# A change to a kernel

A Trainium2 kernel in raw Bass. Each change is traced through the code before it is run; then its result is given, and at the end why.

## The inputs

From the reference program:

~~~python
D_MODEL = 1024
BATCH = 1
SEQ = 256
DEPTH = 2
N_MIXERS = 2
SB_HEADS = 16
SB_HEAD_DIM = D_MODEL // SB_HEADS
SB_BLOCK = 128
RET_HEADS = 4
RET_QK_DIM = D_MODEL // RET_HEADS
RET_V_DIM = 2 * D_MODEL // RET_HEADS
RET_CHUNK = 128
ROPE_BASE = 10000.0
MLP_HIDDEN = 4 * D_MODEL
RMS_EPS = 1e-6
GN_EPS = 1e-6
N_SB_LAYERS = (DEPTH + N_MIXERS - 1) // N_MIXERS
N_RET_LAYERS = DEPTH // N_MIXERS
F32 = jnp.float32
DEPTH_2 = 1
N_META = 16
BLOCK = 128
PAD = BLOCK - N_META
EPS = 1e-6
NEG_INF = -1e30
H_A = 8
DK_A = 128
DV_A = 128
CONV_K = 4
CHUNK = 64
H_B = 8
DH_B = 128
FORGET_BIAS = 2.0
N_KEYS = 128
N_EXPERTS = N_KEYS * N_KEYS
H_P = 8
D_QP = 256
TOPK = 16
PEER_BLOCK = 256
A_QK = H_A * DK_A
A_V = H_A * DV_A
B_W = H_B * DH_B
BRANCH_W = A_V
CONV_CH = 2 * A_QK + A_V
IN_SIZES = (CONV_CH, A_V, H_A, H_A, 3 * B_W, H_B, 2 * D_MODEL)
IN_COLS = 2 * A_QK + 2 * A_V + 2 * H_A + 3 * B_W + H_B + 2 * D_MODEL
_drawn_inputs = setup_inputs
def setup_inputs(seed=0):
    out = dict(first_inputs(seed))
    for name, value in second_inputs(seed + 1).items():
        if name != "x":
            out[name + "_2"] = value
    return out
def setup_inputs(seed=0):
    import zlib
    import numpy as np
    out = dict(_drawn_inputs(seed))
    spreads = {}
    factors = {'norm_mix_2': 4.606,
     'o_norm_a_2': 8.0,
     'q_norm_b_2': 8.0,
     'k_norm_b_2': 8.0,
     'f_bias_2': 4.861,
     'norm_ffn_2': 8.0,
     'peer_wq_2': 4.04,
     'peer_sub_keys_2': 3.98,
     'expert_u_2': 4.446,
     'expert_v_2': 4.003}
    for name, (base, spread) in spreads.items():
        noise = np.random.default_rng([zlib.crc32(name.encode()), seed]).standard_normal(out[name].shape)
        drawn = base * np.exp(spread * noise) if base else spread * noise
        out[name] = jnp.asarray(drawn.astype(out[name].dtype))
    for name, factor in factors.items():
        out[name] = (out[name] * factor).astype(out[name].dtype)
    return out
~~~

## The kernel

This version passes the check below. Parts that the changes do not touch are left out, as marked.

~~~python
from contextlib import ExitStack
import numpy as np
import concourse.bass as bass
from concourse import mybir
F32 = mybir.dt.float32
F32R = mybir.dt.float32r
I32 = mybir.dt.int32
U32 = mybir.dt.uint32
ALU = mybir.AluOpType
ACT = mybir.ActivationFunctionType
AX = mybir.AxisListType.X
P = 128
D = 1024
KD = D // P
S = 256
NT = S // P
META = 16
SM = META + S
# ... lines 19 to 21 left out
H2, DH = 8, 128
HG = 4
CONV_K = 4
CONV_CH = 3 * H2 * DH
KEYS, TOPK, PEER_H = 128, 16, 8
EPS = 1e-6
BANK = 512
# ... lines 29 to 31 left out
NUV = 16
EARLY = 9
AHEAD = 4
FIRST_ROWS = 4
APART = 2
UNITS = PEER_H * NT
GROUPS = [((0, 4), (4, 8), (8, 16))] + [((0, 8), (8, 16))] * (UNITS - 4) + [((0, 4), (4, 8), (8, 12), (12, 16))] * 2 + [((0, 4), (4, 8), (8, 10), (10, 12), (12, 14), (14, 15), (15, 16))]
NEG = -1.0e30
QUARTER = P // 4
COLS_W = BLK // KD
ROWS_K = BLK // BANK
LN_EXP = "natural_log_exp_and_others"
TILES = [(0, META), (META, P), (META + P, P)]
# ... lines 45 to 60 left out
    at = np.cumsum([0, CONV_CH, D, H2, H2, CONV_CH, H2, 2 * D])
# ... lines 62 to 77 left out
    where, at = {}, 0
# ... lines 79 to 88 left out
    before = (p < f)
# ... lines 90 to 112 left out
def vectors(a):
    conv = a["conv_w_2"][0].reshape(CONV_K, CONV_CH // P, P).transpose(2, 1, 0).reshape(P, -1)
# ... lines 115 to 123 left out
    rows = {"g_final": a["g_final"], "g_peer": a["norm_ffn_2"][0]}
# ... lines 125 to 129 left out
        self.sem, self.start, self.total = nc.alloc_semaphore(name), {}, 0
# ... lines 131 to 133 left out
    def at(self, stage, k):
        return self.start[stage] + k
class Steps:
    def __init__(self, nc, name):
        self.sem, self.n = nc.alloc_semaphore(name), 0
# ... lines 139 to 145 left out
COLS = (("mlp_up0", 16), ("ret_qk", 8), ("mlp_up1", 16), ("conv", 12), ("branch_b", 4), ("queries", 8))
STREAM = (("sb_v", 4), ("sb_qk", 8), ("sb_out", 4), ("mlp_up0", 16), ("mlp_down0", 16), ("ret_qk", 8), ("ret_vg", 16),
# ... lines 148 to 153 stand in the diff
TURNED = (("sb", 8), ("mlp0", 8), ("ret", 8), ("ret_out", 8), ("mlp1", 8), ("mixer", 8), ("peer", 8))
HALF_BLOCKS = [(name, s, sub) for name, n in (("fa_qkv", 12), ("delta_z", 4), ("gates", 8), ("branch_a", 4))
# ... lines 156 to 160 left out
FILL_AT = {(g, p): len(CONV_FILLS) + sum(len(x) for x in DELTA_POINTS[:g]) + i for g in range(2) for i, p in enumerate(DELTA_POINTS[g])}
# ... lines 162 to 168 left out
ROW_BUFFER, ROW_TURN, ROW_PRIOR = [], [], []
# ... lines 170 to 183 left out
class Program:
    def __init__(self, nc, ins, out, where):
        self.nc, self.ins, self.out, self.where = nc, ins, out, where
        self.pe, self.dve, self.act, self.pool, self.sp = nc.tensor, nc.vector, nc.scalar, nc.gpsimd, nc.sync
        self.memory()
        self.signals()
    def place(self, name, shape, dt=F32):
        n = 4 * int(np.prod(shape[1:]))
        t = self.nc.alloc_sbuf_tensor_at(name, shape, dt, offset=self.top)
        self.top += (n + 31) // 32 * 32
        self.most = max(self.most, self.top)
        return t
    def place_constants(self, group):
        t = self.place("sb_" + group, [P, self.ins["constants_" + group].shape[1]])
        for name, (rows, at, n) in self.where[group].items():
            self.C[name] = t[0:rows, at:at + n]
        return t
    def memory(self):
        nc = self.nc
        self.top = self.most = (nc.sbuf_base + 63) // 32 * 32
        self.C = {}
        self.psum = nc.alloc_psum_tensor("banks", [P, 8 * BANK], F32)
# ... lines 206 to 236 left out
        self.top = stage
# ... lines 238 to 244 left out
        self.top = stage
# ... lines 246 to 249 left out
        self.top = stage
# ... lines 251 to 256 left out
        self.top = after_always
        self.lam = self.place("lam", [P, 10, SM])
# ... lines 259 to 264 left out
        self.top = max(self.top, mlp_end)
        self.hg = self.place("h_gained", [P, NT, D])
        self.meta_rows = self.place("meta_normed", [META, D])
        self.top = delta
# ... lines 269 to 272 left out
        for old, new in (("dkb", "dM"), ("dgam", "dB")):
# ... lines 274 to 279 left out
            kept = self.place(old, [P, HG, SM])
            self.top = max(self.top, end)
            self.d_kb, self.d_gam = (kept, None) if old == "dkb" else (self.d_kb, kept)
        at = self.top
        self.d_states = self.place("dS", [P, 2, HG * P])
        self.top = at
# ... lines 286 to 290 left out
        self.d_ktail = self.place("dkt", [P, 3, HG * P])
        self.d_bv = self.place("dbv", [P, 3, HG * P])
        after_delta = self.top
        self.top = delta
        self.y = [self.place("gates0", [P, KD, S]), None]
        self.fa_x = self.place("fa_x", [P, 2, NT, SM])
        self.fa_p = self.place("fa_p", [P, 5, P])
        self.fa_v = self.place("fa_v", [P, 3, H2 * P])
        self.fa_stat = self.place("fa_stat", [P, H2, 3, NT])
        at = self.top
        self.fa_sq = self.place("fa_sq", [P, 2, H2, SM])
        after_sq, self.top = self.top, at
        self.branch = [[self.place(f"branch_{n}0", [P, KD, S], F32R) for n in ("hi", "lo")]]
        self.top = max(self.top, after_sq, after_delta)
        at = self.top
# ... lines 306 to 311 stand in the diff
        self.tokens = self.place("tokens", [P, NT, D])
        self.scores = self.place("key_scores", [P, NT, 2 * PEER_H * KEYS])
        self.queries = self.place("queries", [P, 2, 2, S])
        self.pick_from = self.place("pick_from", [P, 2 * KEYS])
        rest = self.top
        self.pick_rest = self.place("pick_rest", [P, 2 * KEYS])
        self.top = rest
# ... lines 319 to 330 left out
        self.index = self.place("index", [P, UNITS, TOPK], I32)
# ... lines 332 to 336 left out
        self.top = slots
# ... lines 338 to 341 left out
        self.top = after_h
# ... lines 343 to 345 left out
    def signals(self):
# ... lines 347 to 362 left out
        self.st, at = {}, 0
# ... lines 364 to 397 left out
        self.h_normed, self.tokens_ready = nc.alloc_semaphore("h_normed"), nc.alloc_semaphore("tokens_ready")
# ... lines 399 to 408 left out
        (self.sb_log, self.sb_kept, self.sb_capped, self.sb_out_hi) = (
            nc.alloc_semaphore("sb_" + n) for n in ("log_made", "kept", "capped", "out_hi"))
# ... lines 411 to 420 left out
        (self.small_hi_made, self.small_lo_made, self.small_done, self.lam_exp_b, self.lam_exp_a, self.lam_y, self.lam_soft,
         self.lam_cum, self.lam_eg, self.lam_tail, self.lam_ready, self.tok_turned, self.tok_ready) = (
            nc.alloc_semaphore(n) for n in (
                "small_hi", "small_lo", "small_rows", "lam_exp_b", "lam_exp_a", "lam_y", "lam_soft", "lam_cum", "lam_eg",
                "lam_tail", "lam_ready", "tok_turned", "tok_ready"))
        self.conv_silu = nc.alloc_semaphore("conv_silu")
        self.conv_moved = nc.alloc_semaphore("conv_padded")
        self.rms_sq, self.rms_sums, self.rms_read, self.rms_ready, self.rms_scaled = (
            s(n) for n in ("rms_squares", "rms_sums", "rms_read", "rms_roots", "rms_scaled"))
        for name, squares, n in (("conv", 8, 8), ("outs", 2, 12)):
            self.rms_sq.plan(name, squares)
            for signal in (self.rms_sums, self.rms_read, self.rms_ready, self.rms_scaled):
# ... lines 433 to 439 stand in the diff
        for group in range(2):
            for n, k in names.items():
                self.d[n].plan(group, k)
        self.first_query = len(HALF_BLOCKS) // 2 + 1
        self.half_made, self.fill_moved = nc.alloc_semaphore("halves_made"), nc.alloc_semaphore("half_blocks_moved")
        self.z_gated = nc.alloc_semaphore("z_gated")
        self.fa_turned, self.fa_gain = nc.alloc_semaphore("fa_v_turned"), nc.alloc_semaphore("fa_gain")
        self.fa_v_put = nc.alloc_semaphore("fa_v_put")
        self.branch_hi = nc.alloc_semaphore("branch_hi_made")
        self.branch_lo = nc.alloc_semaphore("branch_lo_made")
        self.y_gated, self.merged = nc.alloc_semaphore("branches_gated"), nc.alloc_semaphore("branches_added")
        self.merged_hi = nc.alloc_semaphore("merged_hi")
        self.v_in = [nc.alloc_semaphore(f"last_v_landed{j}") for j in range(APART)]
        self.first_half = len(HALF_BLOCKS) // 2 + 2
        self.keyed, self.scored = nc.alloc_semaphore("key_products"), nc.alloc_semaphore("key_scores_moved")
        self.uv_in = [nc.alloc_semaphore(f"uv_landed{j}") for j in range(NUV)]
        (self.indexed, self.neg_top, self.gate_exp, self.dots, self.gelu, self.coefs, self.diags, self.added, self.final) = (
            nc.alloc_semaphore(n) for n in ("indices", "neg_top", "gate_exp", "dots", "gelu", "coefs", "diagonals", "rows_added",
# ... lines 458 to 460 left out
    def bank(self, b, width=BANK):
        return self.psum[:, b * BANK:b * BANK + width]
    def banks(self, first, n, width=BANK):
        return self.psum[:, first * BANK:(first + n) * BANK].rearrange("p (b n) -> p b n", b=n)[:, :, 0:width]
    def sync_blocks(self):
        w, own = self.ins["weights"], N_BLOCKS - AHEAD
        for b in range(own):
            if b == own - 1:
                self.sp.wait_ge(self.rows_done.sem, self.rows_done.at("mix_out", 4))
                self.sync_ahead(own)
# ... lines 471 to 476 stand in the diff
    def sync_ahead(self, b):
        j = b - (N_BLOCKS - AHEAD)
        self.sp.dma_start(self.ahead[j][:, :], self.ins["weights"][b]).then_inc(self.ahead_full[j], 16)
# ... lines 480 to 484 left out
    def scalar_split(self, b):
# ... lines 486 to 492 left out
        for p in range(PARTS):
            f = slice(p * n, (p + 1) * n)
            self.act.activation(self.w_hi[b % SLOTS][:, f], raw[:, f], ACT.Copy).then_inc(self.hi_made, 1)
    def vector_split(self, b, parts=range(PARTS)):
# ... lines 497 to 499 left out
        for p in parts:
            f = slice(p * n, (p + 1) * n)
            self.dve.wait_ge(self.hi_made, PARTS * b + p + 1)
            self.dve.tensor_tensor(self.w_lo[b % SLOTS][:, f], self.landing(b)[0][:, f], self.w_hi[b % SLOTS][:, f],
                                   ALU.subtract).then_inc(self.lo_made, 1)
    def gpsimd_split(self, b, p):
# ... lines 506 to 509 left out
        self.pool.tensor_tensor(self.w_lo[b % SLOTS][:, f], self.landing(b)[0][:, f], self.w_hi[b % SLOTS][:, f],
                                ALU.subtract).then_inc(self.lo_made, 1)
# ... lines 512 to 1095 left out
    def scalar_retention(self):
# ... lines 1097 to 1100 left out
        for hd in range(RET_H):
            for gate, dst, func, put in ((0, self.ret_v, ACT.Copy, self.ret_v_put), (1, self.ret_g, ACT.Silu, self.ret_g_put)):
# ... lines 1103 to 1106 left out
                for t in range(NT):
                    act.activation(dst[:, t, self.head_columns(hd)], self.bank(4 + 2 * gate + t), func,
                                   scale=self.rstd[:, t:t + 1]).then_inc(put, 1)
# ... lines 1110 to 1285 left out
        for name, roots, sums, made in (("mixer", self.mixer_root, self.mixer_sum, self.mixer_sums), ("final", self.rstd, self.final_sum, self.final_sums)):
# ... lines 1287 to 1319 left out
        for _ in range(n):
            self.pe.matmul(self.bank(bank, 3 * P), self.C["ones"][:, :], self.t_now[:, 0:3 * P], start=True, stop=True)
    def scalar_mixer_norm(self):
        self.act.wait_ge(self.turned.sem, self.turned.at("mixer", 4))
        self.act.activation(self.junk_a[:, 0:S], self.bank(2, S), ACT.Copy).then_inc(self.roots_moved.sem, 1)
        for k in range(KD):
            self.act.wait_ge(self.pieces_scaled, k + 2)
            self.act.activation(self.x[0][:, k, META:SM], self.piece_scaled(k), ACT.Copy).then_inc(self.turned_hi.sem, 1)
    def vector_mixer_norm(self):
        dve = self.dve
        dve.wait_ge(self.turned_hi.sem, self.turned_hi.at("mixer", 1))
        dve.tensor_tensor(self.x[1][:, :, 0:META], self.meta_scaled(), self.x[0][:, :, 0:META], ALU.subtract).then_inc(self.turned_lo.sem, 1)
        dve.wait_ge(self.small_hi_made, 1)
        dve.tensor_tensor(self.small[1][:, :, :], self.C["small"].rearrange("p (k n) -> p k n", k=KD), self.small[0][:, :, :],
                          ALU.subtract).then_inc(self.small_lo_made, 1)
        dve.wait_ge(self.turned_lo.sem, self.turned_lo.at("mixer", 1))
        dve.wait_ge(self.roots_moved.sem, self.roots_moved.at("mixer", 1))
        for k in range(KD + 1):
# ... lines 1338 to 1342 left out
            if k:
                dve.wait_ge(self.turned_hi.sem, self.turned_hi.at("mixer", k + 1))
                dve.tensor_tensor(self.x[1][:, k - 1, META:SM], self.piece_scaled(k - 1), self.x[0][:, k - 1, META:SM],
                                  ALU.subtract).then_inc(self.turned_lo.sem, 1)
        self.vector_split(self.st["mlp_down1"].first + self.st["mlp_down1"].n - 1 + SLOTS)
        for t in range(NT):
            dve.wait_ge(self.rooted.sem, self.rooted.at("final", t + 1))
# ... lines 1350 to 1360 stand in the diff
    def small_rows(self, g):
        return self.bank(6, SM)[32 * g:32 * g + H2, :]
    def tensor_small(self):
        pe = self.pe
        pe.wait_ge(self.small_lo_made, 1)
        for k in range(KD):
            mm = self.product(self.bank(6, SM)[0:SMALL_W, :], [y[:, k, :] for y in self.small], [y[:, k, :] for y in self.x],
                              k == 0, k == KD - 1)
        mm.then_inc(self.small_done, 1)
    def scalar_lam(self, i):
        act, row = self.act, self.row
        if i == 0:
            act.preload_act_table_set(LN_EXP)
            act.wait_ge(self.small_done, 1)
            act.activation(row("u"), self.small_rows(0), ACT.Exp, scale=-1.0).then_inc(self.lam_exp_b, 1)
            act.activation(self.stat[0:H2, 0:1], self.C["a_log"][:, :], ACT.Exp).then_inc(self.lam_exp_a, 1)
        elif i == 2:
            act.wait_ge(self.lam_cum, 1)
            act.activation(row("eG"), row("G"), ACT.Exp).then_inc(self.lam_eg, 1)
            for c, n in TILES:
                act.activation(row("tail")[:, c:c + n], row("G")[:, c:c + n], ACT.Exp, scale=-1.0,
                               bias=row("G")[:, c + n - 1:c + n]).then_inc(self.lam_tail, 1)
# ... lines 1383 to 1406 left out
                scan = dve.tensor_tensor_scan(row("G")[:, c:c + n], ones[:, 0:n], row("g")[:, c:c + n], 0.0, ALU.mult, ALU.add)
# ... lines 1408 to 1416 left out
            step.of(dve.scalar_tensor_tensor(row("nbe"), row("beta"), -1.0, row("eG"), ALU.mult, ALU.mult))
# ... lines 1418 to 1422 left out
            dve.tensor_tensor_scan(row("ncum"), row("u"), row("t"), 0.0, ALU.mult, ALU.add).then_inc(self.lam_ready, 1)
# ... lines 1424 to 1437 left out
    def token_scalar(self, t, j, h):
        o = (4 * t + j) * H2 + h
        return self.tok[0:TILES[t][1], o:o + 1]
# ... lines 1441 to 1453 left out
        act.activation(squares, squares, ACT.Exp, scale=-0.5).then_inc(self.rms_ready.sem, 1)
# ... lines 1455 to 1461 left out
                pe.wait_ge(self.freed_a.sem, self.freed_a.at("conv", s - 2))
# ... lines 1463 to 1474 left out
            pe.wait_ge(self.rms_sq.sem, self.rms_sq.at("conv", c + 1))
            if c < 3:
                pe.wait_ge(self.freed_a.sem, self.freed_a.at("conv", st.n - 2 + c))
            else:
                pe.wait_ge(self.rms_read.sem, self.rms_read.at("conv", c - 2))
# ... lines 1480 to 1482 left out
        pe.wait_ge(self.rms_read.sem, self.rms_read.at("conv", 8))
# ... lines 1484 to 1493 left out
                act.wait_ge(self.cols_done_v.sem, self.cols_done_v.at("conv", s - 3))
# ... lines 1495 to 1514 left out
        act.wait_ge(self.cols_done_v.sem, self.cols_done_v.at("conv", s + 1))
# ... lines 1516 to 1524 left out
            dve.wait_ge(self.freed_a.sem, self.freed_a.at("conv", s + 1))
# ... lines 1526 to 1545 left out
            dve.wait_ge(self.rms_ready.sem, self.rms_ready.at("conv", c + 1))
# ... lines 1547 to 1550 left out
    def each(self, constant, n, at=0):
# ... lines 1552 to 1565 left out
        return sum(len(self.active(l)) for l in range(1, lvl)) + self.active(lvl).index(t) + 1
# ... lines 1567 to 1589 left out
    def scalar_fill(self, i):
        act = self.act
# ... lines 1592 to 1597 stand in the diff
            act.activation(self.spent(0)[:, c // HG, c % HG, :], self.bank(FILL_BANK, S), ACT.Silu).then_inc(self.fill_moved, 1)
        else:
            act.activation(self.y[c // KD][:, c % KD, :], self.bank(FILL_BANK, S), ACT.Copy if c // KD else ACT.Sigmoid).then_inc(self.fill_moved, 1)
# ... lines 1601 to 1607 left out
        if (group, point) in FILL_AT:
# ... lines 1609 to 1613 left out
    def tensor_delta(self, group):
        pe, C, d = self.pe, self.C, self.d
        q, k, v = self.group_qkv(group)
        def wait(name, n):
# ... lines 1618 to 1634 stand in the diff
            tile = slice(c, c + n)
            kk, qk, kt, vt = (self.bank(b)[0:n, :] for b in range(4))
            if t:
                wait("prod_used", t)
            for hh in range(HG):
                mm = pe.matmul(kk[:, hh * n:(hh + 1) * n], k[:, hh, tile], self.d_kb[:, hh, tile], start=True, stop=True)
                if t:
                    mm = pe.matmul(qk[:, hh * n:(hh + 1) * n], k[:, hh, tile], q[:, hh, tile], start=True, stop=True)
            mm.then_inc(d["prod"].sem, 1)
            if t:
                wait("turn_used", t)
# ... lines 1646 to 1648 left out
            mm.then_inc(d["turn"].sem, 1)
            fill(3 + t)
            wait("masked", t + 1)
# ... lines 1652 to 1657 left out
        wait("A", 3)
        for lvl in range(1, 7):
            for t in self.active(lvl):
# ... lines 1661 to 1663 left out
                if lvl > 1:
                    wait("T", self.level_count(lvl - 1, t))
                else:
                    wait("T0", t + 1)
# ... lines 1668 to 1694 left out
        H = [slice(hh * P, (hh + 1) * P) for hh in range(HG)]
        for t, (c, n) in enumerate(TILES):
# ... lines 1697 to 1699 left out
            if t:
                ks = self.bank(0)
# ... lines 1702 to 1704 left out
                mm.then_inc(d["ks"].sem, 1)
                fill(19 + 2 * t)
                wait("rhs", t)
# ... lines 1708 to 1713 left out
            wait("vn", t + 1)
            if t < 2:
# ... lines 1716 to 1718 left out
                mm.then_inc(d["sp"].sem, 1)
# ... lines 1720 to 1730 left out
    def scalar_delta(self, group):
# ... lines 1732 to 1735 left out
        for c, n in TILES:
            act.wait_ge(d["rows_used"].sem, d["rows_used"].at(group, 1))
            act.activation(self.d_gam[0:n, :, c:c + n], self.d_gam[0:n, :, c:c + n], ACT.Exp).then_inc(d["gam"].sem, 1)
        fill(1)
        fill(2)
        for t, (c, n) in enumerate(TILES):
# ... lines 1742 to 1749 stand in the diff
            act.activation(self.of("dA", t), self.bank(4 + t)[0:n, 0:HG * n].rearrange("p (h n) -> p h n", h=HG),
                           ACT.Copy).then_inc(d["A"].sem, 1)
        fill(6)
        fill(7)
        for lvl in range(1, 7):
            for t in self.active(lvl):
                n, i, whole = TILES[t][1], self.level_count(lvl, t), self.whole(lvl, t)
                rows, cols = (P // 2, P // 2) if whole else (n, n)
                act.wait_ge(d["M"].sem, d["M"].at(group, i))
                act.activation(self.of("dM", t)[0:rows, :, 0:n // 2],
                               self.level_bank(t, 0)[0:rows, 0:HG * n // 2].rearrange("p (h n) -> p h n", h=HG), ACT.Copy)
                act.activation(self.of("dT", t)[0:rows, :, 0:cols],
                               self.level_bank(t, 1)[0:rows, 0:HG * cols].rearrange("p (h n) -> p h n", h=HG),
                               ACT.Copy).then_inc(d["M1"].sem, 1)
            fill(6 + 2 * lvl)
            fill(7 + 2 * lvl)
        for t, (c, n) in enumerate(TILES):
# ... lines 1767 to 1771 left out
            act.activation(self.d_vn[0:n, :], self.bank(1)[0:n, :], ACT.Copy).then_inc(d["vn"].sem, 1)
            fill(20 + 2 * t)
        fill(25)
    def vector_delta(self, group):
        dve, d, step = self.dve, self.d, self.v_step
        q, k, v = self.group_qkv(group)
        last = self.d_last
        def wait(name, n):
# ... lines 1780 to 1791 stand in the diff
        if group == 0:
# ... lines 1793 to 1802 stand in the diff
        fill(2)
        dve.wait_ge(step.sem, step.n)
        for t, (c, n) in enumerate(TILES):
# ... lines 1806 to 1808 left out
            wait("prod", t + 1)
            wait("gam", t + 1)
            first = dve.tensor_tensor(at, kk[:, 0:HG * n].rearrange("p (h n) -> p h n", h=HG), self.d_gam[0:n, :, tile], ALU.mult)
            if t == 0:
                first.then_inc(d["prod_used"].sem, 1)
                wait("prod_used", 1)
# ... lines 1815 to 1817 left out
            dve.tensor_tensor(at, at, self.each("earlier", n), ALU.mult).then_inc(d["masked"].sem, 1)
            if t:
                x = self.d_attn[:, t - 1, :].rearrange("p (h n) -> p h n", h=HG)
                dve.tensor_tensor(x, qk[:, :].rearrange("p (h n) -> p h n", h=HG), self.d_gam[0:n, :, tile],
                                  ALU.mult).then_inc(d["prod_used"].sem, 1)
                wait("prod_used", t + 1)
                dve.tensor_tensor(x, x, self.each("not_later", P), ALU.mult).then_inc(d["attn"].sem, 1)
            fill(3 + t)
            wait("masked", t + 1)
            step.of(dve.tensor_tensor(self.of("dTT", t), at, self.each("next", n), ALU.mult))
            dve.wait_ge(step.sem, step.n)
            dve.tensor_tensor(self.of("dTT", t), self.each("ident", n), self.of("dTT", t), ALU.subtract).then_inc(d["T0"].sem, 1)
        fill(6)
        fill(7)
        for lvl in range(1, 7):
            fill(6 + 2 * lvl)
            for t in self.active(lvl):
# ... lines 1835 to 1838 left out
                wait("Z", i)
                wait(*(("T", self.level_count(lvl - 1, t)) if lvl > 1 else ("T0", t + 1)))
                dve.tensor_tensor(tt, tt, pzt, ALU.subtract).then_inc(d["T"].sem, 1)
            fill(7 + 2 * lvl)
        H = [slice(hh * P, (hh + 1) * P) for hh in range(HG)]
        for t, (c, n) in enumerate(TILES):
            St, new = self.d_states[:, 1 - t % 2, :], self.d_states[:, t % 2, :]
            if t:
                ks = self.bank(0)
# ... lines 1848 to 1854 stand in the diff
            ps = self.bank(2)
            if t == 0:
                wait("sp", 1)
# ... lines 1858 to 1860 left out
            if t == 1:
                wait("sp", 2)
                wait("state", 1)
                for hh in range(HG):
                    x = dve.scalar_tensor_tensor(new[:, H[hh]], St[:, H[hh]], last[:, hh, t:t + 1], ps[:, H[hh]], ALU.mult, ALU.add)
# ... lines 1866 to 1868 left out
            wait("po", t)
# ... lines 1870 to 1872 left out
    def gpsimd_delta(self, group):
        pool, d, step = self.pool, self.d, self.g_step
        def wait(name, n):
            pool.wait_ge(d[name].sem, d[name].at(group, n))
        wait("prod_used", 3)
        for lvl in range(1, 7):
            for t in self.active(lvl):
# ... lines 1880 to 1882 left out
                if lvl > 1:
                    wait("M", self.level_count(lvl - 1, t))
                else:
                    wait("A", t + 1)
# ... lines 1887 to 1893 left out
    def tensor_outs(self):
# ... lines 1895 to 1899 left out
        for t, (c, n) in enumerate(TILES):
            for half in range(2):
                ps = self.bank(j)[0:n, :]
                for hh in range(4):
                    tr = pe.transpose(ps[:, hh * P:(hh + 1) * P], v[:, 4 * half + hh, c:c + n], C["ident"][:, :])
                tr.then_inc(self.fa_turned, 1)
                j += 1
        self.tensor_fill(BETWEEN_FILLS[0])
        pe.wait_ge(self.fa_v_put, 6)
        for c in range(12):
            pe.wait_ge(self.rms_sq.sem, self.rms_sq.at("outs", 1 if c < 4 else 2))
            if c >= 3:
                pe.wait_ge(self.rms_read.sem, self.rms_read.at("outs", c - 2))
            self.tensor_sums(self.out_squares(c)[0], c, self.out_squares(c)[1])
# ... lines 1914 to 1931 left out
    def scalar_branch_hi(self, c):
        heads = slice(2 * c, 2 * c + 2)
        self.act.wait_ge(self.rms_scaled.sem, self.rms_scaled.at("outs", 8 + c + 1))
        self.act.activation(self.branch[0][0][:, heads, :], self.delta_outputs()[:, heads, :], ACT.Copy).then_inc(self.branch_hi, 1)
    def vector_branch_lo(self, c):
        heads = slice(2 * c, 2 * c + 2)
        self.dve.wait_ge(self.branch_hi, c + 1)
        self.dve.tensor_tensor(self.branch[0][1][:, heads, :], self.delta_outputs()[:, heads, :], self.branch[0][0][:, heads, :],
                               ALU.subtract).then_inc(self.branch_lo, 1)
    def vector_outs(self):
# ... lines 1942 to 1947 left out
        j = 0
        for t, (c, n) in enumerate(TILES):
            for half in range(2):
                dve.wait_ge(self.fa_turned, j + 1)
                dve.tensor_copy(self.fa_v[0:n, t, half * 512:half * 512 + 512], self.bank(j)[0:n, :]).then_inc(self.fa_v_put, 1)
                j += 1
        self.vector_fill(BETWEEN_FILLS[0])
        dve.wait_ge(self.fa_gain, 1)
        for c in range(12):
# ... lines 1957 to 1960 left out
            dve.scalar_tensor_tensor(x, x, gain, self.out_squares(c)[0], ALU.mult, ALU.mult).then_inc(self.rms_scaled.sem, 1)
# ... lines 1962 to 1968 left out
            if c in (3, 6, 10):
                self.vector_fill(self.OUT_FILLS[{3: 3, 6: 7, 10: 10}[c]])
        for c in range(2, 4):
            self.vector_branch_lo(c)
    def tensor_forgetting(self):
        pe, C = self.pe, self.C
        q, k = self.fa_qkv[:, 0:H2, :], self.fa_qkv[:, H2:2 * H2, :]
# ... lines 1976 to 1981 stand in the diff
                    pe.wait_ge(*self.attended("shifted", "fa", i - 1))
# ... lines 1983 to 1985 left out
                for t in range(NT):
                    mm = self.tensor_pick(self.fa_scores(i, t), "ncum", i, t, META + P * (t + 1), start=False)
# ... lines 1988 to 1991 left out
            if h >= 0:
                pe.wait_ge(*self.attended("weights", "fa", h + 1))
                if h:
                    pe.wait_ge(*self.attended("outputs", "fa", h))
                for t in range(NT):
                    for j in range(t + 2):
                        n = TILES[j][1]
                        mm = pe.matmul(self.fa_values(t, 1), self.fa_v[0:n, j, h * P:(h + 1) * P], self.fa_p[0:n, 2 * t + j, :],
                                       start=(j == 0), stop=(j == t + 1))
                mm.then_inc(self.attention["values"].sem, 1)
            if 1 <= i <= H2:
                if i == 1:
# ... lines 2004 to 2006 left out
            if 0 <= h < H2:
# ... lines 2008 to 2010 left out
                for t in range(NT):
                    for j in range(t + 2):
                        c, n = TILES[j]
# ... lines 2014 to 2026 left out
    def fa_values(self, t, tiles):
        return self.bank(6)[:, t * P:(t + tiles) * P]
    def scalar_forgetting(self):
        act, fs = self.act, self.fa_stat
        for i in range(H2 + 3):
# ... lines 2032 to 2038 left out
            if h >= 0:
                act.wait_ge(*self.attended("outputs", "fa", h + 1))
                act.activation(self.branch[1][0][:, h, 0:S], self.spent(1)[:, h // HG, h % HG, :], ACT.Copy).then_inc(self.branch_hi, 1)
# ... lines 2042 to 2130 left out
    def tensor_experts(self):
# ... lines 2132 to 2185 left out
        for n in range(FIRST_ROWS, UNITS * TOPK):
# ... lines 2187 to 2189 left out
    def scored_at(self, s, t):
        return (t + 3 if s == 0 else NT * (s + 1) + t + 1)
    def tensor_row(self, n):
        pe, u, k = self.pe, n // TOPK, n % TOPK
        t = u % NT
        if n == UNITS * TOPK - 1:
            pe.wait_ge(self.diags, n + 1)
        elif k % 2 == 0:
            pe.wait_ge(self.diags, n + 1 + int(k < TOPK - 2 or u < UNITS - 1))
        if n >= UNITS * TOPK - APART:
            pe.wait_ge(self.v_in[n - (UNITS * TOPK - APART)], 16)
        for half in range(2):
            f = slice(D + half * BANK, D + (half + 1) * BANK)
            mm = pe.matmul(self.bank(2 * t + half), self.diag[:, k, :], self.uv[ROW_BUFFER[n]][:, f],
                           start=(u < NT and k == 0), stop=(u >= UNITS - NT and k == TOPK - 1), skip_group_check=True)
            if n == UNITS * TOPK - 1 and half == 0:
# ... lines 2206 to 2209 left out
    def scalar_experts(self):
        act, st = self.act, self.st["queries"]
        self.scalar_squares("peer", self.tokens[:, 1, :])
        def scored(s):
            act.wait_ge(self.keyed, s + 2)
            for t in range(NT):
                act.wait_ge(self.rooted.sem, self.rooted.at("peer", t + 1))
                act.activation(self.scores[:, t, s * 2 * KEYS:(s + 1) * 2 * KEYS], self.bank(SCORE_BANK[s])[:, t * 2 * KEYS:(t + 1) * 2 * KEYS],
                               ACT.Copy, scale=self.rstd[:, t:t + 1]).then_inc(self.scored, 1)
        def first_scored(j, t):
            act.wait_ge(self.keyed, j + 1)
            act.wait_ge(self.rooted.sem, self.rooted.at("peer", t + 1))
            act.activation(self.scores[:, t, j * KEYS:(j + 1) * KEYS], self.bank(SCORE_BANK[j])[:, t * KEYS:(t + 1) * KEYS], ACT.Copy,
                           scale=self.rstd[:, t:t + 1]).then_inc(self.scored, 1)
        for s in range(st.n):
# ... lines 2225 to 2227 left out
            act.activation(self.queries[:, s % 2, 1, :], self.query_bank(s, 1), ACT.Copy).then_inc(self.freed_a.sem, 1)
# ... lines 2229 to 2255 left out
        act.wait_ge(self.coefs, sum(len(x) for x in GROUPS[:u]) + g + 1)
# ... lines 2257 to 2365 left out
    def vector_dots(self, u, k0, k1):
        dve, t = self.dve, u % NT
        for k in range(k0, k1):
            n = u * TOPK + k
            rows = self.uv[ROW_BUFFER[n]][:, 0:D]
# ... lines 2371 to 2379 left out
        dve.wait_ge(self.gelu, sum(len(x) for x in GROUPS[:u]) + g + 1)
# ... lines 2381 to 2410 left out
    def sync_program(self):
        sp = self.sp
        sp.dma_start(self.h[:, :, :], self.ins["x"].rearrange("o (t p) d -> p (o t) d", p=P)).then_inc(self.x_landed, 16)
        self.sync_blocks()
        rows = self.out.rearrange("o (t p) d -> t p (o d)", p=P)
# ... lines 2416 to 2431 left out
        for group in range(2):
# ... lines 2433 to 2452 left out
        for group in range(2):
# ... lines 2454 to 2475 left out
        for group in range(2):
# ... lines 2477 to 2482 left out
    def gpsimd_program(self):
# ... lines 2484 to 2487 left out
        self.gpsimd_retention()
        self.gpsimd_meta()
        self.gpsimd_between()
        for group in range(2):
            self.gpsimd_delta(group)
        self.gpsimd_experts()
    def build(self):
        self.sync_program()
        self.tensor_program()
# ... lines 2497 to 2510 left out
    for group, names in groups.items():
# ... lines 2512 to 2524 left out
~~~

## The check

Each version is built for the chip and then run in the instruction-level simulator with its race detector on. The run must end, and the outputs must be finite and agree with the reference within bounds. A version can fail by a data race, a semaphore race, a deadlock, NaN or inf, wrong values, a read of memory that it has not written, or a refusal by the build. The simulator fills memory that was never written with NaN and refuses most reads of bytes that still belong to an earlier tile.

## Change 1, to the kernel above

~~~diff
--- before.py
+++ after.py
@@ -148,6 +148,8 @@
           ("ret_out", 8), ("mlp_up1", 16), ("mlp_down1", 16), ("conv", 12), ("fa_qkv", 12), ("delta_z", 4),
           ("gates", 8), ("branch_a", 4), ("branch_b", 4), ("mix_out", 4), ("queries", 8))
 N_BLOCKS = sum(n for _, n in STREAM)
+CONV_AT = sum(n for _, n in STREAM[:10])
+SPREAD_AT = (CONV_AT + 9, CONV_AT + 12 + 8)
 HALVES = {"sb_v": 2, "sb_out": 2, "mlp_down0": 2, "ret_out": 2, "mlp_down1": 2, "mix_out": 2}
 SQUARES = (("sb", 1, 1), ("mlp0", 1, 1), ("ret", 1, 1), ("mlp1", 1, 1), ("meta", 1, 0), ("peer", 1, 1))
 ROOTS = (("sb", 2), ("ret", 2), ("meta", 1), ("mixer", 2), ("final", 2), ("peer", 2))
@@ -306,6 +308,9 @@
         self.branch.append([self.place(f"branch_{n}1", [P, KD, SM], F32R) for n in ("hi", "lo")])
         self.top = at
         self.fa_qkv = self.place("fa_qkv", [P, 3 * H2, SM])
+        at = self.top
+        self.d_rows = self.place("drows", [P, HG, 2, SM])
+        self.top = at
         self.y[0], self.y[1] = self.place("gates_a", [P, KD, S]), self.y[0]
         self.top = before_mixer
         self.t_peer = self.place_constants("peer")
@@ -433,7 +438,7 @@
                 signal.plan(name, n)
         self.gates_b = nc.alloc_semaphore("second_gates")
         self.rows_spread = nc.alloc_semaphore("rows_spread")
-        names = {"rows": 3, "rows_used": 3, "gam": 3, "prod": 3, "prod_used": 3, "turn": 3, "turn_used": 3, "masked": 3, "attn": 2,
+        names = {"rows_used": 3, "gam": 3, "prod": 3, "prod_used": 3, "turn": 3, "turn_used": 3, "masked": 3, "attn": 2,
                  "back": 3, "A": 3, "T0": 3, "B": 13, "M": 15, "M1": 15, "Z": 15, "T": 15, "ks": 2,
                  "rhs": 2, "pv": 3, "vn": 3, "sp": 2, "po": 2, "state": 2, "out": 2}
         self.d = {n: s("d_" + n) for n in names}
@@ -471,6 +476,8 @@
                 self.sync_ahead(own + 1)
             if b >= SLOTS:
                 self.sp.wait_ge(self.lo_made, PARTS * (b - SLOTS + 1))
+            if b in SPREAD_AT:
+                self.sync_spread(SPREAD_AT.index(b))
             self.sp.dma_start(self.raw[b % SLOTS][:, :], w[b]).then_inc(self.block_full[b % SLOTS], 16)
         self.sync_ahead(own + 2)
         self.sync_ahead(own + 3)
@@ -1350,11 +1357,26 @@
             dve.tensor_scalar(self.h[:, t, :], self.hg[:, t, :], self.rstd[:, t:t + 1], None, ALU.mult).then_inc(self.h_normed, 1)
     def row(self, name):
         return self.lam[0:H2, self.LAM.index(name), :]
-    LAM = ("beta", "G", "nbe", "tail", "eG", "ncum", "y", "t", "u", "g")
+    LAM = ("nbe", "tail", "beta", "G", "eG", "ncum", "y", "t", "u", "g")
+    SPREAD = 16 * 2 * HG
+    def sync_spread(self, group):
+        sp, beta, eg, kept = self.sp, self.LAM.index("beta"), self.LAM.index("eG"), self.LAM.index("ncum") + 1
+        if group == 0:
+            sp.wait_ge(self.lam_ready, 1)
+            sp.wait_ge(self.lam_eg, 1)
+            sp.wait_ge(self.h_normed, NT)
+        else:
+            sp.wait_ge(self.d["rows_used"].sem, self.d["rows_used"].at(0, 3))
+        for hh in range(HG):
+            h = group * HG + hh
+            sp.dma_start(self.d_rows[:, hh], self.lam[h:h + 1, None, beta:beta + 2, :].to_broadcast([1, P, 2, SM])).then_inc(self.rows_spread, 16)
+            sp.dma_start(self.lam[:, kept + hh, :], self.lam[h:h + 1, None, eg, :].to_broadcast([1, P, SM])).then_inc(self.rows_spread, 16)
+    def rows_landed(self, group):
+        return self.rows_spread, 16 + (group + 1) * self.SPREAD
     def scalar_spread(self):
+        at = self.LAM.index("ncum")
         self.act.wait_ge(self.lam_ready, 1)
-        for j in range(1, 4):
-            self.act.dma_start(self.lam[j * QUARTER:j * QUARTER + H2, 0:6, :], self.lam[0:H2, 0:6, :]).then_inc(self.rows_spread, 16)
+        self.act.dma_start(self.lam[QUARTER:QUARTER + H2, at, :], self.lam[0:H2, at, :]).then_inc(self.rows_spread, 16)
     def tensor_pick(self, out, name, h, quarter, width, start=True):
         at = slice(quarter * QUARTER, quarter * QUARTER + H2)
         return self.pe.matmul(out, self.C["pick"][at, h * P:(h + 1) * P], self.lam[at, self.LAM.index(name), 0:width], start=start, stop=True)
@@ -1592,6 +1614,8 @@
         name, s, sub, b = self.fill(i)
         c = 2 * s + sub
         act.wait_ge(*self.fill_made(i))
+        if name == "gates" and c == 0:
+            act.wait_ge(self.d["rows_used"].sem, self.d["rows_used"].at(1, 3))
         if name == "fa_qkv":
             act.activation(self.fa_qkv[:, c, :], self.bank(FILL_BANK, SM), ACT.Copy).then_inc(self.fill_moved, 1)
         elif name == "delta_z":
@@ -1618,17 +1642,9 @@
             pe.wait_ge(d[name].sem, d[name].at(group, n))
         def fill(point):
             self.fill_point(self.tensor_fill, group, point)
-        if group == 0:
-            pe.wait_ge(self.rows_spread, 16 * 3)
-        for j, name in enumerate(("G", "beta", "eG")):
-            if j:
-                wait("rows_used", j)
-            for hh in range(HG):
-                h = group * HG + hh
-                mm = self.tensor_pick(self.bank(hh, SM), name, h, hh, SM)
-            mm.then_inc(d["rows"].sem, 1)
+        for j in range(3):
             fill(j)
-        wait("rows_used", 3)
+        wait("rows_used", 2)
         if group == 0:
             pe.wait_ge(self.conv_silu, self.st["conv"].n)
         for t, (c, n) in enumerate(TILES):
@@ -1742,8 +1758,8 @@
             act.wait_ge(d["turn"].sem, d["turn"].at(group, t + 1))
             for hh in range(HG):
                 h, f = group * HG + hh, slice(hh * P, (hh + 1) * P)
-                act.activation(self.d_ktail[0:n, t, f], self.bank(2)[0:n, f], ACT.Copy, scale=self.token_scalar(t, 3, h))
-                made = act.activation(self.d_bv[0:n, t, f], self.bank(3)[0:n, f], ACT.Copy, scale=self.token_scalar(t, 0, h))
+                act.activation(self.d_ktail[0:n, t, f], self.bank(2)[0:n, f], ACT.Copy, scale=self.token_scalar(t, 1, h))
+                made = act.activation(self.d_bv[0:n, t, f], self.bank(3)[0:n, f], ACT.Copy, scale=self.token_scalar(t, 2, h))
             made.then_inc(d["turn_used"].sem, 1)
             fill(3 + t)
             act.wait_ge(d["back"].sem, d["back"].at(group, t + 1))
@@ -1780,12 +1796,12 @@
             dve.wait_ge(d[name].sem, d[name].at(group, n))
         def fill(point):
             self.fill_point(self.vector_fill, group, point)
-        rows = self.banks(0, HG, SM)
-        wait("rows", 1)
+        beta, rows = self.d_rows[:, :, 0, :], self.lam[:, self.LAM.index("ncum") + 1:, :]
+        dve.wait_ge(*self.rows_landed(group))
         for t, (c, n) in enumerate(TILES):
             for hh in range(HG):
-                g = dve.tensor_scalar(self.d_gam[0:n, hh, c:c + n], self.bank(hh)[0:n, c:c + n],
-                                      self.token_scalar(t, 1, group * HG + hh), 0.0, ALU.subtract, ALU.min)
+                g = dve.tensor_scalar(self.d_gam[0:n, hh, c:c + n], self.d_rows[0:n, hh, 1, c:c + n],
+                                      self.token_scalar(t, 3, group * HG + hh), 0.0, ALU.subtract, ALU.min)
                 if (t, hh) != (2, HG - 1):
                     step.of(g)
         g.then_inc(d["rows_used"].sem, 1)
@@ -1793,10 +1809,8 @@
             for i in CONV_FILLS:
                 self.vector_fill(i)
         fill(0)
-        wait("rows", 2)
-        dve.tensor_tensor(self.d_kb[:, :, :], k, rows, ALU.mult).then_inc(d["rows_used"].sem, 1)
+        dve.tensor_tensor(self.d_kb[:, :, :], k, beta, ALU.mult).then_inc(d["rows_used"].sem, 1)
         fill(1)
-        wait("rows", 3)
         for t, (c, n) in enumerate(TILES):
             step.of(dve.tensor_copy(last[:, :, t:t + 1], rows[:, :, c + n - 1:c + n]))
         dve.tensor_tensor(self.d_qe[:, :, :], q[:, :, META:SM], rows[:, :, META:SM], ALU.mult).then_inc(d["rows_used"].sem, 1)
@@ -1848,7 +1862,7 @@
                 wait("ks", t)
                 wait("turn_used", 3)
                 for hh in range(HG):
-                    x = dve.scalar_tensor_tensor(self.d_rhs[:, H[hh]], ks[:, H[hh]], self.token_scalar(t, 2, group * HG + hh),
+                    x = dve.scalar_tensor_tensor(self.d_rhs[:, H[hh]], ks[:, H[hh]], self.token_scalar(t, 0, group * HG + hh),
                                                  self.d_bv[:, t, H[hh]], ALU.mult, ALU.add)
                 x.then_inc(d["rhs"].sem, 1)
                 fill(19 + 2 * t)
@@ -1976,6 +1990,7 @@
         for i in range(H2 + 2):
             if i < H2:
                 if i == 0:
+                    pe.wait_ge(*self.rows_landed(1))
                     pe.wait_ge(self.rms_read.sem, self.rms_read.at("outs", 12))
                     pe.wait_ge(self.rms_scaled.sem, self.rms_scaled.at("outs", 8))
                 if i >= 2:
~~~

### Trace

1. The diff in order.
   - `CONV_AT` and `SPREAD_AT` are added. They are stream positions for SP.
   - `d_rows` `[P,4,2,272]` is placed after `fa_qkv`, sharing its start with `gates_a`.
   - `d["rows"]` is dropped.
   - `sync_blocks` calls `sync_spread`.
   - `LAM` is reordered. `sync_spread` and `rows_landed` are new, and `scalar_spread` shrinks to one DMA of row `ncum`.
   - `scalar_fill` gains a wait before the first `gates` half.
   - PE loses the pick matmuls and waits for `rows_used` 2 instead of 3.
   - The `token_scalar` columns become 3→1, 0→2, 1→3 and 2→0.
   - DVE reads SBUF rows instead of banks 0 to 3.
   - `tensor_forgetting` waits for `rows_landed(1)`.

2. Stream positions. The first ten entries give 4+8+4+16+16+8+16+8+16+16 = 112. `SPREAD_AT` is then (121, 132): conv block 9 and `fa_qkv` block 8.

3. `d_rows` size. It takes 4·2·272·4 = 8704 B per partition, against 8192 B for `gates_a`. The growth is 512 B at that point and the full total cannot be formed. `fa_qkv` ends where `d_rows` begins, so the `fa_qkv` fills do not touch it.

4. Can the first spread land on live data? Its address was free at gate time, but it is now written during conv. `sp.wait_ge(self.h_normed, NT)` covers the DVE reads of `hg`. `lam_ready` follows the small rows, and so follows the mixer norm. The rest of the address plan is left out.

5. Does the first spread lock SP? SP holds block 121 until `lam_ready`, `lam_eg` and `h_normed`. `h_normed` comes after DVE splits block 111+SLOTS, which is at most 120 for SLOTS up to 9. The steps at which lam pieces sit inside conv are left out. A piece placed after the split of block 121 would lock, but no printed line puts one there.

6. The second spread waits for `rows_used` at (0,3), value 3. DVE gives this after `fill(1)` of group 0, following the conv fills. Block 132 carries halves 16 and 17, while those early fills are few. Group 0 needs block 132 only after many of its own fills. The lists are partly hidden, but no cycle is visible.

7. Semaphore counts. ACT adds 16. Group 0 adds 8 DMAs · 16 = 128, so its target is 144. Group 1's target is 16+256 = 272. Can group 1 increments fill the 144? They are issued after `rows_used` 3, which DVE raises only after passing 144. Each target equals the whole sum possible at that time, so a partial DMA cannot be mistaken for a complete one.

8. Source rows. `beta` is index 2, so `beta:beta+2` takes beta and G. `eG` is 4. Destinations are rows 6 to 9 (`y`, `t`, `u`, `g`), exactly four in a `[P,10,SM]` tensor. The last printed reader of `u` and `t` is the `ncum` scan, which raises `lam_ready`. Group 1 reads partitions 4 to 7 of rows 2 to 4, which group 0 never overwrites. `eG` is covered by `lam_eg`. The source repeats through a zero step inside one partition; the Trainium skill's DMA page allows a source to repeat. The destination takes partitions from dim 0, so both sides are lawful. The leading size-1 dim on the source is a shape difference for which no refusing rule is printed.

9. `ncum` for forgetting. `tensor_pick(..., "ncum", i, t, ...)` uses quarters 0 and 1. Quarter 1, partitions 32 to 39, is written by ACT's DMA. The 272 wait includes that 16. Rows in quarters 2 and 3 were used only by the removed picks.

10. Token columns. New `LAM` starts nbe, tail, beta, G. Tail is 1, beta 2, G 3 and nbe 0, matching all four edited calls. The code that turns the rows is left out; it must follow `LAM` order.

11. Overwrite in group 1. Rows 6 to 9 and `d_rows` are rewritten after `rows_used` 3, attached to the `d_qe` product. The earlier `last` copies, gate subtractions and `d_kb` product lie before it on DVE's strict FIFO.

12. Removed PE→DVE waits, group 1. Does DVE now overwrite `d_gam`, `d_kb` or `d_qe` while PE is still in group 0? `d_kb` and `d_gam` also underlie `dM` and `dB`. DVE's group 0 tail has `wait("po", t)` with t=2, after every level product on PE, whose matmuls complete in program order. The aliases are closed by that wait.

13. Removed waits, group 0. `wait("rows", 2)` also told DVE that its own conv scaling of `k` had completed, through `rows_used` 1. The product `d_kb = k·beta` now follows twelve gate instructions, the conv fills and `fill(0)`. A same-engine read after write is not made safe by the automatic DRAIN after each DVE op, though the measured stale cases are consecutive instructions and one intervening DVE op removes them. Whether a wait on `rms_scaled` stands at the end of the conv vector code is left out. This stays the thinnest ordering.

14. PE waits for 2 instead of 3. Banks 0 to 3 no longer hold rows, so `d_qe` does not guard them. PE reads `d_qe` much later, after `wait("masked", t + 1)`, whose DVE producer follows `d_qe`. Before group 0, PE has waited for `rms_read` 8. Before group 1 the bank readers are done through `vn` for ACT and through the wait for `rows_used` for DVE.

15. The gates wait. `gates` half 0 is index 24+8 = 32. It waits for `rows_used` (1,3), value 6, protecting `d_rows` from `gates_a`. It would lock only if index 32 fell in group 0 or at the very start of group 1. Group 0 has points 0 to 25 at most, plus a few conv fills. The exact list is left out.

16. Operand rules. The new DVE inputs are SBUF fp32 starting at partition 0, as are their partners. No PSUM or quadrant rule is met.

17. Weighing. No printed line yields a certain fault. The riskiest new access is the broadcast into `lam` rows 6 to 9 and `d_rows`. It is closed by `lam_ready`, `h_normed` and `rows_used` at (0,3) before the writes, and by the exact 144 and 272 before the reads. Residual risks are a lock from hidden fill or lam positions, and step 13. The forecast is a pass.

Verdict before the run: it passes the check (chance of passing: 70 in 100).

### Result

The version failed with a data race.

~~~text
RaceCondition: Single-core race (core 0)
READ(conv_out_100) without proper synchronization with prior op WRITE(conv_out_100) which is DVE instruction #625, but this READ is only synchronized with DVE instructions through #619.
Prior Instruction I-13024 : DVE TensorScalarPtr wait:S[rms_roots]>=5 out=[dt.float32@conv_out_100_set+2176:[[6528, 128], [1, 544]]] in=[dt.float32@conv_out_100_set+2176:[[6528, 128], [1, 544]], 1, dt.float32@conv_sq1_105_set:[[2176, 128], [1, 544]]] op0=AluOpType.mult reverse0=False op1=AluOpType.mult reverse1=False apply_transpose=False is_tensor_scalar_addr=False is_scalar_tensor_tensor=True is_tensor_tensor_scan=False negate_second_output=False  update:S[rms_scaled]++1
Current Instruction I-13048 : DVE TensorTensor out=[dt.float32@dkb_110_set:[[1088, 128], [1, 1088]]] in=[dt.float32@conv_out_100_set+2176:[[6528, 128], [1, 1088]], dt.float32@drows_141_set:[[2176, 128], [544, 4], [1, 272]]] op=AluOpType.mult  update:S[d_rows_used]++1
~~~

## Trying a fix

Step 13: DVE #625, I-13024, scales `k` heads 0 and 1 from offset 8·272 = 2176; the `d_kb` product, I-13048, reads them but is ordered only through #619. Dropping `wait("rows", 2)` lost completion of #625. A wait on `rows_used` 1, raised after the scaling, restores it.

~~~diff
--- before.py
+++ after.py
@@ -1810,4 +1810,5 @@
                 self.vector_fill(i)
         fill(0)
+        wait("rows_used", 1)
         dve.tensor_tensor(self.d_kb[:, :, :], k, beta, ALU.mult).then_inc(d["rows_used"].sem, 1)
         fill(1)
~~~

The last gate subtraction raises `rows_used` 1 behind all conv scaling in DVE order, so the wait covers `k` for `d_kb` and `q` for `d_qe`. It cannot lock, since that subtraction is already issued, and no count or space changes. In group 1 the same wait counts to 4. The remaining risk is a later fault that this one hid: reuse of the `d_rows` address, the hidden fill positions, or another order that the removed PE waits carried. Chance of passing: 77 in 100.

The patched version passed the check.

The pass confirms that a wait on `rows_used` 1 orders the reported read; the patched version was not run on a chip. It cures the fault with a real completion wait, slightly wider than needed: it also waits for the twelve gate subtractions, and again in group 1, where `k` was scaled long before. It keeps the SBUF spread. The same wait orders the `q` scalings before `d_qe`.

## Why change 1 failed

A VectorE read after a VectorE write needs a semaphore wait or an explicit drain; the race detector's message enforces this. Before the change, a round trip protected these lines: PE raised the second `rows` only after `wait("rows_used", j)` with j=1. The Trainium skill's VectorE page agrees on the rule, but its measured stale reads disappear with one intervening VectorE op, and at least twelve intervene here, so harm on a chip is unlikely (not run).

The trace in hindsight. Step 13 reached the exact place but did not count it as a fault. Step 17 wrongly named the broadcast as the riskiest new access and wrongly forecast a pass. The argument from the twelve intervening gate instructions concerns the chip's measured behaviour, while the check runs a race detector. The same skill page adds that AWS's compiler treats such a read as needing a semaphore.

The printed code gave the warning: even neighbouring VectorE steps wait on themselves, as in `wait("prod_used", 1)` before the next op on `at`, and `dve.wait_ge(step.sem, step.n)` comes only after `fill(2)`. Step 13 also leaned on a possible wait at the end of the conv code, which is left out; the message, with its order only through #619, shows that no wait there covered #625.

Step 11 is a different case. There another engine, SP, waits for `rows_used` 3, which VectorE raises on the completion of an instruction later in its own queue. The patched version rests on the same order when `rows_used` 1 stands for the scalings before it, and it passed. The counts 144 and 272 in step 7 and the column mapping in step 10 recount correctly.

To carry over. When a change removes a cross-engine wait, follow what that wait proved about the waiting engine's own earlier writes, and check that a remaining or added semaphore wait still proves it before that engine reads them. Intervening instructions on the queue do not satisfy the race detector.
